# A change to a kernel

A Trainium2 kernel in raw Bass. Each change is traced through the code before it is run; then its result is given, and at the end why.

## The inputs

From the reference program:

~~~python
D_MODEL = 1024
BATCH = 1
SEQ = 1024
DEPTH = 1
HEAD_DIM = 64
D_ATTN = D_MODEL // 2
N_HEADS = D_ATTN // HEAD_DIM
DILATED_GROUPS = ((128, 1), (512, 4), (2048, 16))
N_GROUPS = len(DILATED_GROUPS)
N_QKV = 3 * N_GROUPS * N_HEADS * HEAD_DIM
D_HYENA = D_MODEL // 2
HYENA_ORDER = 2
FILTER_EMB = 33
FILTER_WIDTH = 64
DECAY_TARGET = 1e-2
FAST_DECAY_PCT = 0.3
SLOW_DECAY_PCT = 1.5
N_IN = N_QKV + D_ATTN + 3 * D_HYENA + D_HYENA + 2 * D_MODEL
DEEPNORM_ALPHA = (2 * DEPTH) ** 0.25
DEEPNORM_BETA = (8 * DEPTH) ** -0.25
LN_EPS = 1e-5
D_MIX = D_MODEL
SSM_WIDTH = D_MIX // 2
SSM_GROUP = 16
SSM_GROUPS = SSM_WIDTH // SSM_GROUP
SSM_STATE = 64
MLA_HEADS = 4
QK_NOPE = 128
QK_ROPE = 64
QK_DIM = QK_NOPE + QK_ROPE
V_HEAD = 128
MLA_WIDTH = MLA_HEADS * V_HEAD
Q_LORA = 256
KV_LORA = 128
PLE_DIM = 256
ROPE_THETA = 10000.0
Q_BLOCK = 128
RMS_EPS = 1e-6
DT_MIN = 1e-3
DT_MAX = 1e-1
MAX_POS_OFFSET = 4096
DEEPNORM_ALPHA_2 = (2 * DEPTH) ** 0.25
D_IN = sum(IN_SPLITS)
def setup_inputs(seed=0):
    out = dict(first_inputs(seed))
    for name, value in second_inputs(seed + 1).items():
        if name != "x":
            out[name + "_2"] = value
    return out
def setup_inputs(seed=0):
    import zlib
    import numpy as np
    out = dict(_drawn_inputs(seed))
    spreads = {}
    factors = {'b_ada': 4.304,
     'b_in': 5.459,
     'conv_b': 4.704,
     'filt_bias': 3.695,
     'b_out': 8.0,
     'ln_b': 5.656,
     'ln_emb_b_2': 2.901,
     'a_re_2': 64.0,
     'a_im_2': 64.0,
     'log_dt_2': 64.0,
     'b_re_2': 64.0,
     'b_im_2': 64.0,
     'c_re_2': 64.0,
     'c_im_2': 64.0,
     'w_glu_2': 7.655,
     'b_glu_2': 64.0,
     'q_norm_g_2': 8.0,
     'kv_norm_g_2': 8.0,
     'ln_b_2': 2.841}
    for name, (base, spread) in spreads.items():
        noise = np.random.default_rng([zlib.crc32(name.encode()), seed]).standard_normal(out[name].shape)
        drawn = base * np.exp(spread * noise) if base else spread * noise
        out[name] = __import__('jax').numpy.asarray(drawn.astype(out[name].dtype))
    for name, factor in factors.items():
        out[name] = (out[name] * factor).astype(out[name].dtype)
    return out
~~~

## The kernel

This version passes the check below. Parts that the changes do not touch are left out, as marked.

~~~python
import math
from contextlib import ExitStack
import numpy as np
import concourse.bass as bass
from concourse import mybir
fp32 = mybir.dt.float32
fp32r = mybir.dt.float32r
i32 = mybir.dt.int32
ALU = mybir.AluOpType
ACT = mybir.ActivationFunctionType
AX = mybir.AxisListType
P = 128
ARENA = 53200
S = 1024
D = 1024
KT = D // P
NT = S // P
HD = 64
CH = 512
# ... lines 20 to 80 left out
class Count:
    def __init__(self, sem):
        self.sem, self.n = sem, 0
    def by(self, ins):
        self.n += 1
        return ins.then_inc(self.sem, 1)
class Kernel:
    def __init__(self, nc, io):
        self.nc, self.io = nc, io
        self.ctx = ExitStack()
        self.A = self.ctx.enter_context(nc.sbuf_tensor("arena", [P, ARENA], fp32))
        self.base = nc.sbuf_base - ARENA * 4
        self.PS = self.ctx.enter_context(nc.psum_tensor("banks", [P, 8, 512], fp32))
        self.phase_sems = []
        self.out_done = self.ctx.enter_context(nc.semaphore("out_done"))
        self.wout_in = [self.ctx.enter_context(nc.semaphore(f"wout_in{k}")) for k in range(KT)]
# ... lines 97 to 102 stand in the diff
        return self.shaped(self.A[:, off:off + int(np.prod(dims))], dims)
    def part(self, name, off, *dims):
        n = int(np.prod(dims))
        assert off + n <= ARENA, (off, n)
        t = self.nc.alloc_sbuf_tensor_at(name, [P, n], fp32r, offset=self.base + 4 * off)
        return self.shaped(t[:, :], dims)
# ... lines 109 to 125 left out
    (lh, ll), (rh, rl) = lhs, rhs
    nc.tensor.matmul(out, ll, rh, start=start, stop=False)
    nc.tensor.matmul(out, lh, rl, start=False, stop=False)
    return nc.tensor.matmul(out, lh, rh, start=False, stop=stop)
# ... lines 130 to 132 left out
IDENT = 0
COLS1 = 128
COLS2 = COLS1 + 128
MODT = COLS2 + 64
GATE = MODT + 16
# ... lines 138 to 141 left out
HT = 1408
# ... lines 143 to 150 left out
MERGED, WRING = SLOT[5], SLOT[7]
# ... lines 152 to 157 left out
def reduced_sine_argument(nc, link, out, x, k, quarter=0.0, signal=None):
# ... lines 159 to 170 left out
def front(K):
    nc, io, PS = K.nc, K.io, K.PS
    flat = lambda banks: banks.rearrange("p a b -> p (a b)")
    tile = lambda slot, i, n=1: K.at(SLOT[slot] + CH * i, n * CH)
    def two(a, b):
        (sa, i), (sb, j) = a, b
        first, step = SLOT[sa] + CH * i, SLOT[sb] + CH * j - SLOT[sa] - CH * i
# ... lines 178 to 180 left out
    ident, cols1, cols2, modT, gate = K.at(IDENT, P), K.at(COLS1, N_COLS1), K.at(COLS2, 64), K.at(MODT, 16), K.at(GATE, D)
# ... lines 182 to 193 left out
    rows = K.at(o, 2, P); o += 2 * P
# ... lines 195 to 205 left out
    K.h_parts = [(K.part(f"h{c}_hi", HT_HI + 2 * S * c, 2, S), K.part(f"h{c}_rest", HT + 2 * S * c, 2, S)) for c in range(KT // 2)]
# ... lines 207 to 220 left out
    def inverse_tiles(l):
        slot, i = ((4, 4), (4, 6), (4, 0), (4, 2), (3, 0), (3, 2), (3, 4), (3, 6))[l]
# ... lines 223 to 228 left out
    with ExitStack() as ctx:
# ... lines 230 to 232 left out
        x_in, wada_in, mat_in, w_in = [s(f"x_in{i}") for i in range(4)], [s(f"wada_in{i}") for i in range(6)], [s(f"mat_in{n}") for n in range(8)], [s(f"w_in{b}") for b in range(2)]
        spill_out, h1_in = s("spill_out"), s("h1_in")
        order, rows_tr, rows_ready = s("order"), s("rows_tr"), s("rows_ready")
# ... lines 236 to 241 left out
        w_hi, w_rest, proj_mm, p_ready, conv_done, t_done, row_ready = s("w_hi"), s("w_rest"), s("proj"), s("p"), s("conv"), s("t"), s("row")
# ... lines 243 to 245 left out
        def _(sp):
            def load_w(T):
# ... lines 248 to 250 left out
                sp.dma_start(w_slots[:, T % 2, :].rearrange("p (k n) -> p k n", n=P), w[:, :, c0:c0 + P]).then_inc(w_in[T % 2], 16)
            def load_matrix(name, l):
                sp.dma_start(mats[:, l, :], io[name][l]).then_inc(mat_in[l], 16)
            sp.dma_start(ident, io["ident"]).then_inc(row1_in, 16)
# ... lines 255 to 263 left out
            sp.dma_start(rows[0:72, 0, :], io["b_in"].rearrange("o (n p) -> (o n) p", p=P)).then_inc(row0_in, 16)
            sp.dma_start(rows[72:108, 0, :], io["conv_w"].rearrange("o t (n p) -> (o t n) p", p=P)).then_inc(row0_in, 16)
            sp.dma_start(rows[108:120, 0, :], io["conv_b"].rearrange("o (n p) -> (o n) p", p=P)).then_inc(row0_in, 16)
# ... lines 267 to 277 left out
            sp.dma_start(gate_bias[0:1, :], io["b_ada"][0:1, 2 * D:3 * D]).then_inc(bias_in, 16)
# ... lines 279 to 316 left out
        def _(pool):
# ... lines 318 to 324 left out
            def rest(T):
                hi, lo = w_parts[T % 2]
                pool.wait_ge(w_hi, T + 1)
                nc.gpsimd.tensor_tensor(lo, w_slots[:, T % 2, :], hi.bitcast(fp32), ALU.subtract).then_inc(w_rest, 1)
# ... lines 329 to 341 left out
        def _(pe):
# ... lines 343 to 371 left out
            def modulation(pair):
# ... lines 373 to 375 left out
                if pair:
                    pe.wait_ge(mod_taken, 2 * pair)
# ... lines 378 to 396 left out
            def forward(g, l, base, first, ready, mm, loads):
# ... lines 398 to 401 left out
                ins = leaf_inputs(l, base, first)
# ... lines 403 to 407 left out
            def inverse(a, l):
# ... lines 409 to 411 left out
                H = spectrum(a, l)
# ... lines 413 to 423 left out
            def to_rows(T):
# ... lines 425 to 427 left out
                last.then_inc(t_done, 1)
# ... lines 429 to 453 left out
            nc.tensor.transpose(PS[:, 7, 128:256], rows[:, 1, :], ident).then_inc(rows_tr, 1)
# ... lines 455 to 460 left out
            nc.tensor.transpose(PS[:, 7, 0:128], rows[:, 0, :], ident).then_inc(rows_tr, 1)
# ... lines 462 to 496 left out
        def _(act):
            def decays(stage, t):
# ... lines 499 to 505 left out
                dst = late[:, t % 2] if stage else two((3, t), (4, t))
# ... lines 507 to 511 left out
            def modulation_rows(pair):
                act.wait_ge(mod_done, 2 * pair + 2)
                for e in range(2):
                    dst = mod[64 * e:64 * e + 1, pair * 512:(pair + 1) * 512] if pair < 2 else gate_row[64 * e:64 * e + 1, :]
                    nc.scalar.copy(dst, PS[64 * e:64 * e + 1, 2 + e, :]).then_inc(mod_taken, 1)
# ... lines 517 to 525 left out
            def round_h(h):
                for c in range(4):
                    half = slice(h * 512, (h + 1) * 512)
# ... lines 529 to 540 left out
            def take_rows(T):
                act.wait_ge(t_done, T + 1)
                dst, c = (z_rows if T < X1 else x1_rows), T % 4
# ... lines 544 to 548 left out
            def take_projection(T):
# ... lines 550 to 562 left out
                for h in range(2):
                    act.wait_ge(proj_mm, 2 * T + h + 1)
                    half = slice(h * 512, (h + 1) * 512)
                    src = PS[:, 2 * (T % 2) + h, :]
                    if T < GHY:
                        dst = ub if T < X2 else x2[:, T - X2, :]
# ... lines 569 to 571 left out
                    else:
                        t, dst = T - 16, pair_dest[T - 16][:, half]
                        if t in (1, 2, 4, 5, 7, 8):
                            src, dst = src.rearrange("p (n r) -> p r n", r=8), pair_dest[t].rearrange("p (r n) -> p r n", r=8)[:, :, 64 * h:64 * h + 64]
# ... lines 576 to 579 left out
            def take_inverse(a, l):
# ... lines 581 to 583 left out
                src, dst = PS[:, 4 + 2 * (l % 2):6 + 2 * (l % 2), :], inverse_tiles(l)
# ... lines 585 to 650 left out
        def _(dve):
            chain = Count(order)
            def link(ins, signal=None):
                signal = signal or chain
                signal.by(ins)
                dve.wait_ge(signal.sem, signal.n)
# ... lines 657 to 675 left out
            def reciprocals(h):
                part = slice(4 * h, 4 * h + 4)
# ... lines 678 to 721 left out
            def multiply(a, l):
                H = spectrum(a, l)
                hr, hi = H[:, 0, :], H[:, 1, :]
# ... lines 725 to 888 left out
V_JOBS = [list(range(g, min(g + 8, len(V_TILES)))) for g in range(0, len(V_TILES), 8)]
# ... lines 890 to 898 left out
VECS = 1408 + 64
def dilated_attention(K):
    nc, io, PS = K.nc, K.io, K.PS
# ... lines 902 to 910 left out
    nm = K.at(o, 2, 2); o += 4
    mx, den, d2 = (K.at(o + 16 * n, 8, 2) for n in range(3)); o += 48
# ... lines 913 to 920 left out
    sb = K.at(o, 2, 384); o += 768
# ... lines 922 to 925 left out
    pt = K.at(o, 2, 384); o += 768
# ... lines 927 to 929 left out
    hT, cols1, ident = K.at(HT, KT, S), K.at(COLS1, N_COLS1), K.at(IDENT, P)
# ... lines 931 to 966 left out
        rows = [("v", j + 1, n) for n in range(4)] if j + 1 < pairs else []
# ... lines 968 to 972 left out
    with ExitStack() as ctx:
        s = lambda n: K.sem("da_" + n)
        w_hi, w_rest, y_out = s("w_hi"), s("w_rest"), s("y_out")
        w_in, sel_in = [s(f"w_in{b}") for b in range(2)], s("sel_in")
        proj_mm, proj_ready, order = s("proj_mm"), s("proj_ready"), s("order")
        t_done, t_taken = s("t_done"), s("t_taken")
# ... lines 979 to 1168 left out
        def _(act):
# ... lines 1170 to 1177 left out
            def take_projection(n):
# ... lines 1179 to 1189 left out
                if by_residue(T):
                    src, dst = src.rearrange("p (n r) -> p r n", r=8), dest(T).rearrange("p (r n) -> p r n", r=8)[:, :, 64 * h:64 * h + 64]
# ... lines 1192 to 1284 left out
        def _(dve):
            chain = Count(order)
            diff, weighed, outputs = Count(comb_d), Count(wts_ready), Count(y_ready)
            def link(ins, signal=chain):
                signal.by(ins)
                dve.wait_ge(signal.sem, signal.n)
# ... lines 1291 to 1372 left out
            def branch_rest(raw, parts, n):
                hi, lo = parts[n % 2]
# ... lines 1375 to 1378 left out
            for m in range(32):
                k, half = m % 16 // 2, slice(m % 2 * 512, (m % 2 + 1) * 512)
# ... lines 1381 to 1397 left out
X2T = 11648
X2R = X2T + 8192
LATW = X2R
LAT = X2R + KT * 448
LATS = LAT + NT * 448
class RowNorm:
    def __init__(self, nc, dve, link, stat, var_signal, std_sem):
        self.nc, self.dve, self.link, self.stat, self.var, self.std = nc, dve, link, stat, var_signal, std_sem
    def __call__(self, row, gamma, beta, final=None):
# ... lines 1407 to 1415 left out
TC = 8
NCH = S // TC
# ... lines 1418 to 1420 left out
def output_and_states(K):
    nc, io, PS = K.nc, K.io, K.PS
# ... lines 1423 to 1426 left out
    gate, merged, ident, cols2 = K.at(GATE, D), K.at(MERGED, KT, S), K.at(IDENT, P), K.at(COLS2, 64)
# ... lines 1428 to 1455 left out
    K.x2_rows = nc.dram_tensor("x2_rows", (P, NT * D), fp32, kind="Internal").ap()
    over_c = lambda a: a.unsqueeze(2).to_broadcast([P, 16, 16])
    with ExitStack() as ctx:
        s = lambda n: K.sem("os_" + n)
        x_in, mm, t_read, x_used, order = [s("x_in0"), s("x_in1")], s("mm"), s("t_read"), s("x_used"), s("order")
# ... lines 1461 to 1466 left out
        v_mm, v_read, h_ready, y_mm, y_ready, gelu_done = s("v_mm"), s("v_read"), s("h"), s("y_mm"), s("y"), s("gelu")
        block = ctx.enter_context(nc.Block())
        @block.gpsimd
        def _(pool):
# ... lines 1471 to 1476 left out
        def _(sp):
# ... lines 1478 to 1481 left out
            def spill(r):
                sp.wait_ge(row_ready, r + 1)
                sp.dma_start(K.x2_rows[:, r * D:(r + 1) * D], x2r[:, r, :]).then_inc(rows_out, 16)
# ... lines 1485 to 1489 left out
            for n, name in enumerate(("c_re_2", "c_im_2")):
                rows = io[name][0].rearrange("(q g) c p -> (g c) q p", q=4)
                for dup in range(2):
                    sp.dma_start(craw[:, n, :, dup * 64:dup * 64 + 64], rows).then_inc(c_in, 16)
# ... lines 1494 to 1510 left out
        def _(pe):
            def out_rows(r):
                if r >= 2:
                    pe.wait_ge(t_read, r - 1)
                for k in range(KT):
                    if r == 0:
                        pe.wait_ge(K.wout_in[k], 16)
# ... lines 1518 to 1573 left out
            for n in range(8):
                pe.wait_ge(w_ready, n + 1)
                q, g2 = n // 2, n % 2
                half = slice(64 * g2, 64 * g2 + 64)
# ... lines 1578 to 1582 left out
            for n in range(8):
                pe.wait_ge(k_ready, n + 1)
                q, ri = n // 2, n % 2
                for i in range(4):
                    j = 4 * q + i
                    for g2 in range(2):
                        half = slice(64 * g2, 64 * g2 + 64)
                        last = nc.tensor.matmul(PS[half, n, i * P:(i + 1) * P], W[:, j, ri, half], U[:, g2, j, :], start=True, stop=True)
                last.then_inc(v_mm, 1)
# ... lines 1592 to 1601 left out
            for n in range(8):
# ... lines 1603 to 1605 left out
                half = slice(64 * g2, 64 * g2 + 64)
# ... lines 1607 to 1614 left out
        def _(act):
            def take_columns(r):
                for g in range(2):
                    n = 2 * r + g
                    act.wait_ge(tr, n + 1)
                    nc.scalar.copy(x2T[:, 4 * g:4 * g + 4, r:S:8], PS[:, 4 + n % 4, :].rearrange("p (a b) -> p a b", b=P)).then_inc(tr_taken, 1)
# ... lines 1621 to 1623 left out
            def take_inputs(t):
                act.wait_ge(xs_mm, t + 1)
                nc.scalar.copy(xs[:, :, t, :], PS[:, t % 6, :].rearrange("p (g c) -> p g c", c=16)).then_inc(xs_ready, 1)
# ... lines 1627 to 1644 left out
            for n in range(8):
# ... lines 1646 to 1648 left out
                nc.scalar.copy(U[:, n % 2, 4 * (n // 2):4 * (n // 2) + 4, :], PS[:, n, :].rearrange("p (a b) -> p a b", b=P)).then_inc(u_ready, 1)
            for n in range(8):
                act.wait_ge(w_tr, n + 1)
                nc.scalar.copy(W[:, 4 * (n // 2):4 * (n // 2) + 4, n % 2, :], PS[:, n, :].rearrange("p (a b) -> p a b", b=P)).then_inc(w_ready, 1)
            for n in range(8):
                act.wait_ge(k_mm, n + 1)
                nc.scalar.copy(Ksb[0:16, n % 2, 4 * (n // 2):4 * (n // 2) + 4, :], PS[0:16, n, :].rearrange("p (a b) -> p a b", b=P)).then_inc(k_ready, 1)
            act.wait_ge(rows_out, 16 * NT)
            for i in range(NT):
# ... lines 1658 to 1662 left out
                nc.scalar.copy(lat[:, i, :], PS[:, i % 2, 0:448]).then_inc(lat_ready, 1)
# ... lines 1664 to 1668 left out
        def _(dve):
            chain = Count(order)
            def link(ins, signal=chain):
                signal.by(ins)
                dve.wait_ge(signal.sem, signal.n)
# ... lines 1674 to 1714 left out
            def input_factors():
# ... lines 1716 to 1729 left out
                dve.wait_ge(order, chain.n)
            norm = RowNorm(nc, dve, link, stat, Count(var), std)
            rows, used, read = Count(row_ready), Count(x_used), Count(t_read)
            poles()
            dve.wait_ge(K.vec_in, 80)
            for r in range(NT):
# ... lines 1736 to 1744 left out
                row = x2r[:, r, :]
# ... lines 1746 to 1762 left out
            dve.wait_ge(order, chain.n)
# ... lines 1764 to 1781 left out
            for q in range(4):
                js = slice(4 * q, 4 * q + 4)
                dve.wait_ge(v_mm, 2 * q + 2)
                vr, vi = (PS[:, 2 * q + ri, :].rearrange("p (a b) -> p a b", b=NCH) for ri in range(2))
                c, sn_ = Tc[:, js, :], Ts[:, js, :]
                for n, (a, b) in enumerate(((vr, c), (vi, sn_), (vi, c), (vr, sn_))):
                    ins = nc.vector.tensor_tensor(tmp[:, n, :, :], a, b, ALU.mult)
                    if n < 3:
                        chain.by(ins)
                    else:
                        ins.then_inc(v_read, 1)
# ... lines 1793 to 1802 left out
                dve.wait_ge(order, chain.n)
# ... lines 1804 to 1807 left out
                dve.wait_ge(order, chain.n)
# ... lines 1809 to 1813 left out
            for n in range(8):
                q, g2 = n // 2, n % 2
                dve.wait_ge(y_mm, n + 1)
                for i in range(4):
                    g = 2 * (4 * q + i) + g2
                    dst = xs[:, g, :, :]
                    src = PS[:, n, i * P:(i + 1) * P].rearrange("p (t c) -> p t c", c=16)
                    last = nc.vector.tensor_tensor(dst, dst, src, ALU.add)
                last.then_inc(y_ready, 1)
CQT, CKVT, KRT, YMT = VECS, VECS + 2048, VECS + 3072, VECS + 4096
# ... lines 1824 to 1833 stand in the diff
    o = ROPE + 1536
    ss = K.at(LATS, NT, 2)
    rinv, posr, posf, pcol = K.at(o + 16, NT, 2), K.at(o + 32, P), K.at(o + 160, P), K.at(o + 288, NT)
    invf = K.at(o + 296, 32)
    assert o + 328 <= X2T
    yg, ygT, ysT, gmT = K.at(YG, TC, CH), K.at(YGT, 4, S), K.at(YST, 4, S), K.at(GMT, 4, S)
    sg = K.at(YG, 2, 512)
    ang, kk = K.at(YG + 1024, NT, 32), K.at(YG + 1280, NT, 32)
    red, t1, t2 = K.at(YG + 1792, NT, 32), K.at(YG + 2048, NT, 32), K.at(YG + 2304, NT, 32)
    w_slots, wglu = K.at(SECW, 2, KT * P), K.at(SECW + 2 * KT * P, 4, CH)
    o = SECW + 2 * KT * P + 4 * CH
    w_parts = [(K.part(f"p2_w{j}_hi", o + j * KT * P, KT * P), K.part(f"p2_w{j}_rest", SECW + j * KT * P, KT * P)) for j in range(2)]
# ... lines 1846 to 1851 left out
    with ExitStack() as ctx:
        s = lambda n: K.sem("p2_" + n)
        glu_in, w_in, small_in, order = s("glu_in"), [s("w_in0"), s("w_in1")], s("small_in"), s("order")
        y_tr, y_taken, proj_mm, proj_ready, pos_ready, pos_tr = (s(n) for n in ("y_tr", "y_taken", "proj_mm", "proj", "posf", "pos_tr"))
        glu_mm, glu_sig, ys_ready, pos_taken, arg_ready, trig_ready, ms_ready, rms_ready = (s(n) for n in ("glu_mm", "glu_sig", "ys", "pos_taken", "arg", "trig", "ms", "rms"))
        rows_ready, l_tr, l_taken, sig_used = s("rows"), s("l_tr"), s("l_taken"), s("sig_used")
        x_hi, x_rest, w_hi, w_rest = s("x_hi"), s("x_rest"), s("w_hi"), s("w_rest")
        block = ctx.enter_context(nc.Block())
        @block.sync
        def _(sp):
            sp.dma_start(posr[0:NT, :].bitcast(i32), io["positions_2"].rearrange("o (i p) -> (o i) p", p=P)).then_inc(small_in, 16)
            sp.dma_start(invf, bcast_rows(io["inv_freq"])).then_inc(small_in, 16)
            for T in range(8):
                if T >= 2:
                    sp.wait_ge(proj_mm, 2 * (T - 1))
# ... lines 1867 to 1872 stand in the diff
                pool.wait_ge(w_hi, T + 1)
                hi, lo = w_parts[T % 2]
                nc.gpsimd.tensor_tensor(lo, w_slots[:, T % 2, :], hi.bitcast(fp32), ALU.subtract).then_inc(w_rest, 1)
        @block.tensor
        def _(pe):
            for n in range(8):
                c, h = n // 2, n % 2
                for i in range(4):
                    last = nc.tensor.transpose(PS[:, n, i * P:(i + 1) * P], yg[:, 4 * h + i, c * P:(c + 1) * P], ident)
# ... lines 1882 to 1884 left out
            nc.tensor.transpose(PS[:, 7, 0:NT], posf[0:NT, :], ident[0:NT, 0:NT]).then_inc(pos_tr, 1)
# ... lines 1886 to 1909 left out
            for n in range(8):
                c, h = n // 2, n % 2
                if n >= 4:
                    pe.wait_ge(l_taken, n - 3)
# ... lines 1914 to 1918 left out
        def _(act):
            for n in range(8):
                c, h = n // 2, n % 2
                act.wait_ge(y_tr, n + 1)
                dst = ygT[:, c, :].rearrange("p (n t) -> p t n", t=TC)[:, 4 * h:4 * h + 4, :]
                nc.scalar.copy(dst, PS[:, n, :].rearrange("p (a b) -> p a b", b=P)).then_inc(y_taken, 1)
            def round_weights(T):
                act.wait_ge(w_in[T % 2], 16 * (T // 2 + 1))
                nc.scalar.copy(w_parts[T % 2][0], w_slots[:, T % 2, :]).then_inc(w_hi, 1)
            round_weights(0)
            for k in range(KT):
                nc.scalar.copy(x_parts[k][0], x2T[:, k, :]).then_inc(x_hi, 1)
            round_weights(1)
            def take_projection(n):
# ... lines 1933 to 1936 left out
                dst = (ysT if T < 4 else gmT)[:, T % 4, h * 512:(h + 1) * 512]
                nc.scalar.activation(dst, PS[:, 4 + h, :], ACT.Silu).then_inc(proj_ready, 1)
# ... lines 1939 to 1947 left out
                c, h = n // 2, n % 2
                act.wait_ge(glu_mm, n + 1)
                if n >= 2:
                    act.wait_ge(ys_ready, n - 1)
                nc.scalar.activation(sg[:, n % 2, :], PS[:, 6 + h, :], ACT.Sigmoid, bias=cols2[:, 32 + c:33 + c]).then_inc(glu_sig, 1)
                take_projection(8 + n)
# ... lines 1954 to 1960 stand in the diff
        def _(dve):
            chain = Count(order)
            def link(ins, signal=chain):
                signal.by(ins)
                dve.wait_ge(signal.sem, signal.n)
            def tt(out, a, b, op, signal=chain):
# ... lines 1967 to 1973 left out
            for k in range(KT):
                hi, lo = x_parts[k]
                dve.wait_ge(x_hi, k + 1)
                nc.vector.tensor_tensor(lo, x2T[:, k, :], hi.bitcast(fp32), ALU.subtract).then_inc(x_rest, 1)
# ... lines 1978 to 1987 left out
            for out, a, b, op in ((0, cos, sin, ALU.subtract), (32, sin, cos, ALU.add)):
                tt(t1, k1, a, ALU.mult)
                tt(t2, k2, b, ALU.mult)
                tt(kr2[:, :, out:out + 32], t1, t2, op)
# ... lines 1992 to 1994 left out
            for n, (a, b) in enumerate(((0, 256), (256, 384))):
                tt(lat[:, :, a:b], lat[:, :, a:b], rinv[:, :, n:n + 1].to_broadcast([P, NT, b - a]), ALU.mult,
                   chain if n == 0 else Count(rows_ready))
            for n in range(8):
                c, h = n // 2, n % 2
                dve.wait_ge(proj_ready, n + 1)
                d, y = ysT[:, c, h * 512:(h + 1) * 512], ygT[:, c, h * 512:(h + 1) * 512]
# ... lines 2002 to 2027 stand in the diff
            first_job[step - 1] = len(t_jobs)
            t_jobs += [("p", step - 1, b0, min(b0 + 4, i + 1)) for b0 in range(0, i + 1, 4)]
        if step >= 2 and units[step - 2][1] == NT - 1:
# ... lines 2031 to 2093 stand in the diff
                    pe.wait_ge(t_taken, g - 1)
                for b in range(b0, b1):
# ... lines 2096 to 2101 stand in the diff
                if 1 <= step <= len(units):
                    u = step - 1
                    pe.wait_ge(exp_done, u + 1)
                    for g in range(first_job[u], after_unit(u)):
                        transposes(g)
                if step >= 2:
                    u = step - 2
                    h, i = units[u]
                    pe.wait_ge(t_taken, after_unit(u))
                    if u >= 2:
                        pe.wait_ge(o_ready, u - 1)
                    for b in range(i + 1):
                        last = nc.tensor.matmul(PS[:, 6 + u % 2, 0:P], pt[:, u % 2, b * P:(b + 1) * P], vr[:, b, h * P:(h + 1) * P],
                                                start=(b == 0), stop=(b == i))
                    last.then_inc(pv_done, 1)
                    if i == NT - 1:
# ... lines 2118 to 2130 stand in the diff
                    n = (i + 1) * P
                    act.wait_ge(nm_ready, step + 1)
                    nc.scalar.activation(sb[:, step % 2, 0:n], sb[:, step % 2, 0:n], ACT.Exp, bias=nm[:, step:step + 1], scale=QK_SCALE,
                                         accum_out=l[:, step:step + 1]).then_inc(exp_done, 1)
                if step >= 2:
                    u = step - 2
                    h, i = units[u]
                    act.wait_ge(pv_done, u + 1)
                    act.wait_ge(rl_ready, u + 1)
# ... lines 2140 to 2145 stand in the diff
            def link(ins, signal=chain):
                signal.by(ins)
                dve.wait_ge(signal.sem, signal.n)
            for i in range(NT):
                dve.wait_ge(r_mm, i + 1)
                x = PS[:, 4 + i % 4, 0:256].rearrange("p (h e) -> p h e", h=4)
                c, sn = (a[:, i, :].unsqueeze(1).to_broadcast([P, 4, 32]) for a in (cos, sin))
# ... lines 2153 to 2167 stand in the diff
                src = PS[:, 4 + g % 2, 0:dst.shape[1]]
                if gate is None:
                    nc.vector.tensor_copy(dst, src).then_inc(t_taken, 1)
                else:
                    nc.vector.tensor_tensor(dst, src, gate, ALU.mult).then_inc(t_taken, 1)
            for step in range(len(units) + 2):
                if step < len(units):
                    h, i = units[step]
                    n = (i + 1) * P
                    dve.wait_ge(s_done, step + 1)
                    if step >= 2:
                        dve.wait_ge(t_done, after_unit(step - 2))
                    src = PS[:, 2 * (step % 2):2 * (step % 2) + 2, :].rearrange("p a b -> p (a b)")[:, 0:n]
                    nc.vector.tensor_tensor_reduce(out=sb[:, step % 2, 0:n], in0=src, in1=causal[:, S - n:S], scale=1.0, scalar=-3e38,
                                                   op0=ALU.add, op1=ALU.max, accum_out=mx[:, step:step + 1]).then_inc(s_taken, 1)
                    dve.wait_ge(s_taken, step + 1)
                    nc.vector.tensor_scalar(nm[:, step:step + 1], mx[:, step:step + 1], -QK_SCALE, None, ALU.mult).then_inc(nm_ready, 1)
                if 1 <= step <= len(units):
# ... lines 2186 to 2188 left out
                    for g in range(first_job[u], after_unit(u)):
                        _, _, b0, b1 = t_jobs[g]
                        take(g, pt[:, u % 2, b0 * P:b1 * P])
                    dve.wait_ge(exp_done, u + 1)
                    nc.vector.reciprocal(rl[:, u:u + 1], l[:, u:u + 1]).then_inc(rl_ready, 1)
                if step >= 2 and units[step - 2][1] == NT - 1:
# ... lines 2195 to 2200 stand in the diff
    x2r = K.at(X2T, NT, D)
    sources = [YST, YST + 2 * S, YMT, YMT + 2 * S]
    raw = [(K.at(place, 2, S), K.at(X2R + 2 * D * i, 2, D)) for i, place in enumerate(sources)]
    y_parts = [(K.part(f"so_y{i}_hi", GMT + 2 * S * i, 2, S), K.part(f"so_y{i}_rest", place, 2, S)) for i, place in enumerate(sources)]
    o_parts = [(K.part(f"so_o{i}_hi", YG + 2 * D * i, 2, D), K.part(f"so_o{i}_rest", X2R + 2 * D * i, 2, D)) for i in range(4)]
    o = GMT + 4 * 2 * S
    places = [o + D * i for i in range(3)] + [VECS + D * i for i in range(4)] + [ROPE]
    assert o + 3 * D <= ARENA and VECS + 4 * D <= YMT and YST + 4 * S <= GMT
    wpg = [K.at(place, D) for place in places]
    g_parts = [(K.part(f"so_g{k}_hi", YG + D * k, D), K.part(f"so_g{k}_rest", place, D)) for k, place in enumerate(places)]
    stat = K.at(ROPE + D, 16)
    prow, pT, wpp, vec = K.at(X2R, NT, 256), K.at(X2R + 2048, 2, NT, P), K.at(X2R + 4096, 2, D), K.at(X2R + 6144, 2, D)
# ... lines 2213 to 2216 left out
    with ExitStack() as ctx:
        s = lambda n: K.sem("so_" + n)
        wpp_in, p_in, vec_in, order, hi_ready, rest_ready, g_hi, g_rest = (s(n) for n in ("wpp_in", "p_in", "vec_in", "order", "hi", "rest", "g_hi", "g_rest"))
# ... lines 2220 to 2224 left out
        def _(pool):
            for r in range(NT):
                pool.dma_start(x2r[:, r, :], K.x2_rows[:, r * D:(r + 1) * D]).then_inc(row_in[r], 16)
        @block.sync
        def _(sp):
# ... lines 2230 to 2241 left out
        def _(pe):
# ... lines 2243 to 2299 left out
        def _(act):
            for i in range(4):
                nc.scalar.copy(y_parts[i][0], raw[i][0]).then_inc(hi_ready, 1)
                nc.scalar.copy(o_parts[i][0], raw[i][1]).then_inc(hi_ready, 1)
            def round_columns(r):
                act.wait_ge(ut, r + 1)
                nc.scalar.copy(u_parts[r % 2][0], flat(PS[:, 2 * (r % 2):2 * (r % 2) + 2, :])).then_inc(u_hi, 1)
            act.wait_ge(mix, NT)
            for k in range(KT):
# ... lines 2309 to 2311 left out
                nc.scalar.copy(g_parts[k][0], wpg[k]).then_inc(g_hi, 1)
            round_columns(1)
            for n in range(4):
                act.wait_ge(p_tr, n + 1)
                nc.scalar.copy(pT[:, n // 2, 4 * (n % 2):4 * (n % 2) + 4, :], PS[:, 6 + n % 2, :].rearrange("p (a b) -> p a b", b=P)).then_inc(p_taken, 1)
# ... lines 2317 to 2326 left out
        def _(dve):
            chain = Count(order)
            def link(ins, signal=chain):
                signal.by(ins)
                dve.wait_ge(signal.sem, signal.n)
            norm = RowNorm(nc, dve, link, stat, Count(var), std)
            u, used, rows = Count(u_ready), Count(pp_used), Count(row_ready)
            for i in range(4):
                for j, (hi, lo) in enumerate((y_parts[i], o_parts[i])):
                    dve.wait_ge(hi_ready, 2 * i + j + 1)
                    nc.vector.tensor_tensor(lo, raw[i][j], hi.bitcast(fp32), ALU.subtract).then_inc(rest_ready, 1)
# ... lines 2338 to 2341 left out
            def rest_of_columns(r):
                hi, lo = u_parts[r % 2]
                dve.wait_ge(u_hi, r + 1)
                nc.vector.tensor_tensor(lo, flat(PS[:, 2 * (r % 2):2 * (r % 2) + 2, :]), hi.bitcast(fp32), ALU.subtract).then_inc(u_rest, 1)
            for k in range(KT):
                if k == 1:
                    rest_of_columns(0)
                hi, lo = g_parts[k]
                dve.wait_ge(g_hi, k + 1)
                nc.vector.tensor_tensor(lo, wpg[k], hi.bitcast(fp32), ALU.subtract).then_inc(g_rest, 1)
# ... lines 2352 to 2362 left out
    K = Kernel(nc, io)
# ... lines 2364 to 2370 left out
        for step in steps:
# ... lines 2372 to 2382 left out
    arrays, io = {}, {}
# ... lines 2384 to 2386 left out
        io[name] = nc.dram_tensor(f"in_{name}", a.shape, mybir.dt.from_np(a.dtype), kind="ExternalInput").ap()
# ... lines 2388 to 2391 left out
~~~

## The check

Each version is built for the chip and then run in the instruction-level simulator with its race detector on. The run must end, and the outputs must be finite and agree with the reference within bounds. A version can fail by a data race, a semaphore race, a deadlock, NaN or inf, wrong values, a read of memory that it has not written, or a refusal by the build. The simulator fills memory that was never written with NaN and refuses most reads of bytes that still belong to an earlier tile.

## Change 1, to the kernel above

~~~diff
--- before.py
+++ after.py
@@ -97,6 +97,7 @@
         self.yhy_out = self.ctx.enter_context(nc.semaphore("yhy_out"))
         self.branches = nc.dram_tensor("branches", (2, P, 4 * S), fp32, kind="Internal").ap()
         self.vec_in = self.ctx.enter_context(nc.semaphore("vec_in"))
+        self.up_in = self.ctx.enter_context(nc.semaphore("up_in"))
         self.dist_in = self.ctx.enter_context(nc.semaphore("dist_in"))
     def at(self, off, *dims):
         assert off + int(np.prod(dims)) <= ARENA, (off, dims)
@@ -1824,10 +1825,11 @@
 ROPE = VECS + 8192
 YG, YGT, YST, GMT, SECW = 28032, 32128, 36224, 40320, 44416
 RMS_EPS = 1e-6
+W_UQ, W_UK, W_UV = SECW + 7248, LATS + 400, LATW + 3072
 def project_second(K):
     nc, io, PS = K.nc, K.io, K.PS
     ident, cols2, x2T = K.at(IDENT, P), K.at(COLS2, 64), K.at(X2T, KT, S)
-    cqT, ckvT, krT = K.at(CQT, 2, S), K.at(CKVT, S), K.at(KRT, S)
+    cqT, ckvT, kr_parts = K.at(CQT, 2, S), K.at(CKVT, S), K.part("p2_kr", KRT, S)
     lat = K.at(LAT, NT, 448)
     cos, sin = K.at(ROPE, NT, 32), K.at(ROPE + 256, NT, 32)
     kr2 = K.at(ROPE + 512, NT, P)
@@ -1867,6 +1869,11 @@
                 sp.dma_start(w_slots[:, T % 2, :].rearrange("p (k n) -> p k n", n=P), w[:, :, col_of(T):col_of(T) + P]).then_inc(w_in[T % 2], 16)
                 if T == 1:
                     sp.dma_start(wglu, io["w_glu_2"][0].rearrange("(k p) n -> p k n", p=P)).then_inc(glu_in, 16)
+                if T == 4:
+                    wukv = io["w_ukv_2"][0].rearrange("p (h two n) -> p two h n", h=4, two=2)
+                    sp.dma_start(K.at(W_UQ, 2, 768), io["w_uq_2"][0].rearrange("(k p) n -> p k n", p=P)).then_inc(K.up_in, 16)
+                    sp.dma_start(K.at(W_UK, 4, P), wukv[:, 0, :, :]).then_inc(K.up_in, 16)
+                    sp.dma_start(K.at(W_UV, 4, P), wukv[:, 1, :, :]).then_inc(K.up_in, 16)
         @block.gpsimd
         def _(pool):
             for T in range(8):
@@ -1954,7 +1961,7 @@
             for n in range(8):
                 c, h = n // 2, n % 2
                 act.wait_ge(l_tr, n + 1)
-                dst = (cqT[:, c, :] if c < 2 else ckvT if c == 2 else krT)[:, h * 512:(h + 1) * 512]
+                dst = (cqT[:, c, :] if c < 2 else ckvT if c == 2 else kr_parts)[:, h * 512:(h + 1) * 512]
                 scale = cols2[:, 36 + c:37 + c] if c < 3 else 1.0
                 nc.scalar.activation(dst, PS[:, n % 4, :], ACT.Copy, scale=scale).then_inc(l_taken, 1)
         @block.vector
@@ -2002,26 +2009,33 @@
                 tt(d, d, y, ALU.mult)
                 dve.wait_ge(glu_sig, n + 1)
                 nc.vector.tensor_tensor(d, d, sg[:, n % 2, :], ALU.mult).then_inc(ys_ready, 1)
+            for h in range(2):
+                dve.wait_ge(l_taken, 7 + h)
+                rows = kr_parts[64:128, h * 512:(h + 1) * 512]
+                link(nc.vector.tensor_tensor(rows, PS[64:128, 2 + h, :], rows.bitcast(fp32), ALU.subtract))
 MLA_HEADS, ROPE_D = 4, 64
 QK_SCALE = 192 ** -0.5
 def latent_attention(K):
     nc, io, PS = K.nc, K.io, K.PS
     ident = K.at(IDENT, P)
-    cqT, ckvT, krT, ymT, gmT = K.at(CQT, 2, S), K.at(CKVT, S), K.at(KRT, S), K.at(YMT, 4, S), K.at(GMT, 4, S)
+    cqT, ckvT, kr_parts, ymT, gmT = K.at(CQT, 2, S), K.at(CKVT, S), K.part("ml_kr", KRT, S), K.at(YMT, 4, S), K.at(GMT, 4, S)
     cos, sin = K.at(ROPE, NT, 32), K.at(ROPE + 256, NT, 32)
-    knT, qnT = K.at(X2T, 4, S), K.at(X2T + 4096, 4, S)
+    o = ROPE + 512
+    orow = K.at(o, NT, P); o += NT * P
+    mx, nm, l, rl = (K.at(o + 32 * n, 32) for n in range(4))
+    assert o + 128 <= X2T
+    def slot(name, base, step):
+        return [(K.part(f"ml_{name}{j}_hi", base + step * j, S), K.part(f"ml_{name}{j}_rest", base + step * j + S, S)) for j in range(2)]
+    qn, kn, qr = slot("qn", X2T, 4 * S), slot("kn", X2T + 2 * S, 4 * S), slot("qr", SECW, 2 * S)
     vr = K.at(YG, NT, CH)
-    wuq, wukv = K.at(YG + 4096, 2, 4, 192), K.at(YG + 4096 + 1536, 4, 256)
-    causal = K.at(YG + 4096 + 2560, S)
-    qrT = K.at(SECW, 2, S)
-    sb, pt = K.at(SECW + 2048, 2, S), K.at(SECW + 4096, 2, S)
-    orow = K.at(SECW + 6144, NT, P)
-    rope_rows = K.at(SECW + 2048, NT, 4, 64)
-    t1, t2 = K.at(SECW + 4096, 4, 32), K.at(SECW + 4096 + P, 4, 32)
-    o = SECW + 7168
-    mx, nm, l, rl = K.at(o, 32), K.at(o + 32, 32), K.at(o + 64, 32), K.at(o + 96, 32)
+    wuq, wuk, wuv = K.at(W_UQ, 2, 4, 192), K.at(W_UK, 4, P), K.at(W_UV, 4, P)
+    causal, sb, pt = K.at(YGT, S), K.at(YGT + S, 2, S), K.at(SECW + 4 * S, 2, S)
+    rope_rows = [K.at(YGT + 3 * S, NT, 2, 64), K.at(SECW + 6 * S, NT, 2, 64)]
+    t1, t2 = K.at(SECW + 4 * S, 4, 32), K.at(SECW + 4 * S + P, 4, 32)
+    assert SECW + 7 * S <= W_UQ and W_UQ + 1536 <= ARENA
     units = [(h, i) for h in range(MLA_HEADS) for i in range(NT)]
-    t_jobs, first_job, out_job = [], {}, {}
+    UPS = 6
+    t_jobs, first_job, out_job, up_job = [("x", 0, n, 0) for n in range(UPS)], {}, {}, {(0, n): n for n in range(UPS)}
     for step in range(len(units) + 2):
         if 1 <= step <= len(units):
             h, i = units[step - 1]
@@ -2031,63 +2045,85 @@
             h = units[step - 2][0]
             out_job[h] = len(t_jobs)
             t_jobs += [("o", h, 0, 4), ("o", h, 4, 8)]
+        if step < len(units) and units[step][0] + 1 < MLA_HEADS and units[step][1] < UPS:
+            h, i = units[step]
+            up_job[h + 1, i] = len(t_jobs)
+            t_jobs += [("x", h + 1, i, 0)]
     after_unit = lambda u: first_job[u] + (units[u][1] + 4) // 4
+    def next_up(step):
+        if step < len(units):
+            h, i = units[step]
+            return up_job.get((h + 1, i))
+        return None
+    def up_parts(h, n):
+        hi, lo = (qn, kn, qr)[n // 2][h % 2]
+        cols = slice(n % 2 * 512, n % 2 * 512 + 512)
+        return hi[:, cols], lo[:, cols]
     with ExitStack() as ctx:
         s = lambda n: K.sem("ml_" + n)
         wout_in = s("wout_in")
-        w_in, causal_in, order = s("w_in"), s("causal_in"), s("order")
-        up_mm, up_ready, r_mm, r_ready, rt, rt_ready = s("up_mm"), s("up"), s("r_mm"), s("r"), s("rt"), s("rt_ready")
+        causal_in, order = s("causal_in"), s("order")
+        v_mm, v_ready, r_mm, r_ready, up_hi = s("v_mm"), s("v"), s("r_mm"), s("r"), s("up_hi")
         s_done, s_taken, nm_ready, exp_done, t_done, t_taken, pv_done, o_ready, rl_ready = (s(n) for n in ("s", "s_taken", "nm", "exp", "t", "t_taken", "pv", "o", "rl"))
         block = ctx.enter_context(nc.Block())
         @block.sync
         def _(sp):
-            sp.dma_start(wuq, io["w_uq_2"][0].rearrange("(k p) (h n) -> p k h n", p=P, h=4)).then_inc(w_in, 16)
-            sp.dma_start(wukv, io["w_ukv_2"][0].rearrange("p (h n) -> p h n", h=4)).then_inc(w_in, 16)
             sp.dma_start(causal, io["causal"]).then_inc(causal_in, 16)
-            sp.dma_start(K.at(X2R, KT, D), io["w_out_2"][0].rearrange("(k p) n -> p k n", p=P)).then_inc(wout_in, 16)
-            sp.wait_ge(wout_in, 16)
+            w_out = io["w_out_2"][0].rearrange("(k p) n -> p k n", p=P)
+            sp.dma_start(K.at(X2R, 3, D), w_out[:, 0:3, :]).then_inc(wout_in, 16)
+            sp.dma_start(K.at(X2R + 4 * D, 3, D), w_out[:, 4:7, :]).then_inc(wout_in, 16)
+            sp.wait_ge(v_mm, NT)
+            sp.dma_start(K.at(X2R + 3 * D, D), w_out[:, 3, :]).then_inc(wout_in, 16)
+            sp.wait_ge(t_done, up_job[MLA_HEADS - 1, 3] + 1)
+            sp.dma_start(K.at(X2R + 7 * D, D), w_out[:, 7, :]).then_inc(wout_in, 16)
+            sp.wait_ge(wout_in, 64)
         @block.tensor
         def _(pe):
-            pe.wait_ge(w_in, 32)
+            pe.wait_ge(K.up_in, 48)
             for i in range(NT):
                 if i >= 4:
                     pe.wait_ge(r_ready, i - 3)
                 for c in range(2):
                     last = nc.tensor.matmul(PS[:, 4 + i % 4, 0:256], cqT[:, c, i * P:(i + 1) * P], wuq[:, c, :, 128:192], start=(c == 0), stop=(c == 1))
                 last.then_inc(r_mm, 1)
-            for n in range(24):
-                kind, a, h = n // 8, (n % 8) // 2, n % 2
-                if n >= 4:
-                    pe.wait_ge(up_ready, n - 3)
-                out = PS[:, n % 4, :]
-                if kind == 0:
-                    for c in range(2):
-                        last = nc.tensor.matmul(out, wuq[:, c, a, 0:128], cqT[:, c, h * 512:(h + 1) * 512], start=(c == 0), stop=(c == 1))
-                elif kind == 1:
-                    last = nc.tensor.matmul(out, wukv[:, a, 0:128], ckvT[:, h * 512:(h + 1) * 512], start=True, stop=True)
-                else:
-                    last = nc.tensor.matmul(out, ckvT[:, (n % 8) * P:(n % 8 + 1) * P], wukv[:, :, 128:256], start=True, stop=True)
-                last.then_inc(up_mm, 1)
-            pe.wait_ge(r_ready, NT)
-            for n in range(4):
-                pair, h = n // 2, n % 2
-                for i in range(4):
-                    last = nc.tensor.transpose(PS[:, 4 + n, i * P:(i + 1) * P], rope_rows[:, 4 * h + i, 2 * pair:2 * pair + 2, :], ident)
-                last.then_inc(rt, 1)
-            pe.wait_ge(up_ready, 24)
-            pe.wait_ge(rt_ready, 4)
+            for i in range(NT):
+                if i >= 4:
+                    pe.wait_ge(v_ready, i - 3)
+                nc.tensor.matmul(PS[:, i % 4, :], ckvT[:, i * P:(i + 1) * P], wuv, start=True, stop=True).then_inc(v_mm, 1)
             def scores(u):
                 h, i = units[u]
+                if i == 0:
+                    pe.wait_ge(t_taken, up_job[h, UPS - 1] + 1)
                 if u >= 2:
                     pe.wait_ge(s_taken, u - 1)
-                half = slice(64 * (h % 2), 64 * (h % 2) + 64)
+                rows = slice(i * P, (i + 1) * P)
+                (nh, nl), (kh, kl), (rh, rl) = qn[h % 2], kn[h % 2], qr[h % 2]
                 n = (i + 1) * P
                 for c in range(0, n, 512):
-                    e = min(n, c + 512)
+                    e = max(min(n, c + 512), c + 256)
                     out = PS[:, 2 * (u % 2) + c // 512, 0:e - c]
-                    nc.tensor.matmul(out, qnT[:, h, i * P:(i + 1) * P], knT[:, h, c:e], start=True, stop=False)
-                    last = nc.tensor.matmul(out, qrT[half, h // 2, i * P:(i + 1) * P], krT[half, c:e], start=False, stop=True)
+                    nc.tensor.matmul(out, nl[:, rows], kh[:, c:e], start=True, stop=False)
+                    nc.tensor.matmul(out, nh[:, rows], kl[:, c:e], start=False, stop=False)
+                    nc.tensor.matmul(out, rl[0:64, rows], kr_parts[0:64, c:e], start=False, stop=False)
+                    nc.tensor.matmul(out, rh[:, rows], kr_parts[:, c:e], start=False, stop=False)
+                    last = nc.tensor.matmul(out, nh[:, rows], kh[:, c:e], start=False, stop=True)
                 last.then_inc(s_done, 1)
+            def project_up(g):
+                _, h, n, _ = t_jobs[g]
+                if g >= 2:
+                    pe.wait_ge(t_taken, g - 1)
+                out, cols = PS[:, 4 + g % 2, :], slice(n % 2 * 512, n % 2 * 512 + 512)
+                if n < 2:
+                    for c in range(2):
+                        last = nc.tensor.matmul(out, wuq[:, c, h, 0:128], cqT[:, c, cols], start=(c == 0), stop=(c == 1))
+                elif n < 4:
+                    last = nc.tensor.matmul(out, wuk[:, h, :], ckvT[:, cols], start=True, stop=True)
+                else:
+                    for i in range(4):
+                        row = rope_rows[h // 2][:, 4 * (n % 2) + i, h % 2, :]
+                        for half in (slice(0, 64), slice(64, 128)):
+                            last = nc.tensor.matmul(PS[half, 4 + g % 2, i * P:(i + 1) * P], row, ident, start=True, stop=True)
+                last.then_inc(t_done, 1)
             def transposes(g):
                 kind, which, b0, b1 = t_jobs[g]
                 if g >= 2:
@@ -2096,6 +2132,10 @@
                     src = sb[:, which % 2, b * P:(b + 1) * P] if kind == "p" else orow[:, b, :]
                     last = nc.tensor.transpose(PS[:, 4 + g % 2, (b - b0) * P:(b - b0 + 1) * P], src, ident)
                 last.then_inc(t_done, 1)
+            pe.wait_ge(r_ready, NT)
+            pe.wait_ge(v_ready, NT)
+            for g in range(UPS):
+                project_up(g)
             for step in range(len(units) + 2):
                 if step < len(units):
                     scores(step)
@@ -2118,13 +2158,19 @@
                         pe.wait_ge(o_ready, u + 1)
                         for g in range(out_job[h], out_job[h] + 2):
                             transposes(g)
+                if next_up(step) is not None:
+                    project_up(next_up(step))
         @block.scalar
         def _(act):
-            for n in range(24):
-                kind, a, h = n // 8, (n % 8) // 2, n % 2
-                act.wait_ge(up_mm, n + 1)
-                dst = vr[:, n % 8, :] if kind == 2 else (qnT, knT)[kind][:, a, h * 512:(h + 1) * 512]
-                nc.scalar.copy(dst, PS[:, n % 4, :]).then_inc(up_ready, 1)
+            for i in range(NT):
+                act.wait_ge(v_mm, i + 1)
+                nc.scalar.copy(vr[:, i, :], PS[:, i % 4, :]).then_inc(v_ready, 1)
+            def round_up(g):
+                _, h, n, _ = t_jobs[g]
+                act.wait_ge(t_done, g + 1)
+                nc.scalar.copy(up_parts(h, n)[0], PS[:, 4 + g % 2, :]).then_inc(up_hi, 1)
+            for g in range(UPS):
+                round_up(g)
             for step in range(len(units) + 2):
                 if step < len(units):
                     h, i = units[step]
@@ -2140,6 +2186,8 @@
                     if h >= 1:
                         act.wait_ge(t_done, out_job[h - 1] + 2)
                     nc.scalar.activation(orow[:, i, :], PS[:, 6 + u % 2, 0:P], ACT.Copy, scale=rl[:, u:u + 1]).then_inc(o_ready, 1)
+                if next_up(step) is not None:
+                    round_up(next_up(step))
         @block.vector
         def _(dve):
             chain = Count(order)
@@ -2153,15 +2201,22 @@
                 for out, a, b, op in ((0, c, sn, ALU.subtract), (32, sn, c, ALU.add)):
                     link(nc.vector.tensor_tensor(t1, x[:, :, 0:32], a, ALU.mult))
                     link(nc.vector.tensor_tensor(t2, x[:, :, 32:64], b, ALU.mult))
-                    ins = nc.vector.tensor_tensor(rope_rows[:, i, :, out:out + 32], t1, t2, op)
-                    if out:
-                        ins.then_inc(r_ready, 1)
-                        dve.wait_ge(r_ready, i + 1)
-                    else:
-                        link(ins)
-            for n in range(4):
-                dve.wait_ge(rt, n + 1)
-                nc.vector.tensor_copy(qrT[:, n // 2, (n % 2) * 512:(n % 2 + 1) * 512], PS[:, 4 + n, :]).then_inc(rt_ready, 1)
+                    for pair in range(2):
+                        ins = nc.vector.tensor_tensor(rope_rows[pair][:, i, :, out:out + 32], t1[:, 2 * pair:2 * pair + 2, :], t2[:, 2 * pair:2 * pair + 2, :], op)
+                        if out and pair:
+                            ins.then_inc(r_ready, 1)
+                        else:
+                            chain.by(ins)
+                    dve.wait_ge(order, chain.n)
+                dve.wait_ge(r_ready, i + 1)
+            def rest_of_up(g):
+                _, h, n, _ = t_jobs[g]
+                dve.wait_ge(up_hi, UPS * h + n + 1)
+                hi, lo = up_parts(h, n)
+                half = slice(0, 64 if n >= 4 else P)
+                nc.vector.tensor_tensor(lo[half, :], PS[half, 4 + g % 2, :], hi[half, :].bitcast(fp32), ALU.subtract).then_inc(t_taken, 1)
+            for g in range(UPS):
+                rest_of_up(g)
             dve.wait_ge(causal_in, 16)
             def take(g, dst, gate=None):
                 dve.wait_ge(t_done, g + 1)
@@ -2195,6 +2250,8 @@
                     h = units[step - 2][0]
                     for n, g in enumerate(range(out_job[h], out_job[h] + 2)):
                         take(g, ymT[:, h, n * 512:(n + 1) * 512], gmT[:, h, n * 512:(n + 1) * 512])
+                if next_up(step) is not None:
+                    rest_of_up(next_up(step))
 def second_output(K):
     nc, io, PS = K.nc, K.io, K.PS
     ident = K.at(IDENT, P)
~~~

### Trace

1. Hunks in order.
- Kernel: semaphore `up_in`.
- Constants `W_UQ`, `W_UK`, `W_UV`. `krT` becomes the fp32r part `p2_kr`.
- SP at `T == 4`: three weight DMAs onto `K.up_in`.
- ACT: destination of n = 6, 7 is `kr_parts`. DVE: a subtract into rows 64:128.
- Attention layout: `orow` and the statistics move under X2T; two-slot `qn`, `kn`, `qr`; `rope_rows` split in two; `t_jobs` gains "x" jobs.
- SP: w_out in four DMAs, final wait 64.
- PE: v stage on banks 0-3, five-product scores, `project_up` on banks 4-5. ACT: `v_ready`, `round_up`. DVE: split rope writes, `rest_of_up`.

2. Addresses. YG=28032, YGT=32128, YST=36224, SECW=44416, X2T=11648, X2R=LATW=19840, LAT=23424, LATS=27008. W_UQ = 51664, end 53200 = ARENA exactly. W_UK = 27408..27920, below YG. W_UV = 22912..23424, ending at LAT. `ss` holds 27008..27024, and `w_parts` hi ends at 50560. `x_parts` is defined in left-out lines 1846-1851, so whether it avoids 22912 and 51664 cannot be read. The printed views do not touch the new ranges.

3. Attention layout. qn/kn fill 11648..19840. qr fills 44416..48512, pt 48512..50560, rope_rows[1] 50560..51584, then W_UQ. causal 32128..33152, sb ..35200, rope_rows[0] ..36224 = YST, which stays live and untouched. orow 10176..11200, statistics ..11328 < X2T. t1/t2 sit in pt, whose first write follows the rope stage on DVE. Nothing live overlaps.

4. Weight loads. `w_ukv_2` is viewed as (h two n) with n=128: k is two=0 and v is two=1, matching the former 0:128 and 128:256. `K.at(W_UQ, 2, 768)` is reread as (2,4,192), the same bytes. Three DMAs give 48, and PE waits `K.up_in` 48, the full total.

5. kr. ACT n=6, 7 writes banks 2, 3 to both column halves and raises `l_taken` to 7, 8. DVE waits 7+h and reads PS[64:128, 2+h], the same bank, after ACT has finished with it. Rows 64:128 hold the duplicate kr in the earlier design, since the old scores read `krT[half]`. They become kr minus hi. Input and output coincide element by element, and only one input is in PSUM. `link` waits for completion. Every row is written before the next phase reads it as `ml_kr`, at the same address and dtype.

6. w_out DMAs over live weights? Slots 0-2 end at 22912, just before W_UV; slots 4-6 are 23936..27008. Slot 3 covers W_UV and waits `v_mm` 8. Slot 7 covers W_UK and waits `t_done` for up_job[3,3]+1, the last `wuk` reader. PE completes in program order, so those waits cover the reads and, through PE's wait, the earlier weight DMAs. 4×16 = 64 matches.

7. Rope on DVE. For i=0, out=0: both pair writes go through `chain.by` and are awaited by `order`. For out=32: pair 0 is on chain, pair 1 on r_ready, and both are awaited before t1 is rewritten. Could PE see pair 0 unfinished at r_ready 8? The Trainium skill's ScalarE/VectorE queues are strict FIFO (PSUM page), and pair 0 precedes the incrementing instruction; besides, the printed `last.then_inc(y_ready, 1)` pattern relies on that. Shapes are [P,2,32] in the pair writes.

8. Job order. Jobs 0..5 are head 0. Step 0 adds g=6 for (1,0). Step 1: p job g=7, x job g=8. Step 9 (head 1, i=1): p jobs for unit 8, o jobs for head 0, then x (2,1). PE issues p transposes, PV, o transposes, `project_up`; DVE takes p, o, then `rest_of_up`. Both follow list order. At (3,*) no x jobs exist and `next_up` gives None, as `up_job` has no head 4.

9. Banks 4-5. Job g waits `t_taken` g-1, which covers job g-2 in the same bank. In an x job ACT reads first; DVE waits `up_hi` 6h+n+1. For (1,0) that is 7, and ACT's seventh increment is that job. ACT and DVE therefore never read the bank together. First entry to bank 4 follows r_ready 8; scores enter banks 0-3 after v_ready 8. The v stage at i=4 reuses bank 0 after v_ready 1.

10. Are slots overwritten while read? Head 2 parts go to slot 0 during head 1. ACT waits `t_done` of a job PE issues after scores(8), so all head 0 scores are complete. DVE writes lo after ACT. Scores at (h,0) wait `t_taken` up_job[h,5]+1, three steps after that job.

11. Deadlock? In step k PE issues scores(k), ACT makes exp(k) from nm(k), and DVE needs s_done(k) before takes of k-1. `project_up` at k needs only jobs before it in the list; those of step k DVE takes after exp(k-1) and o_ready; ACT reaches those before `round_up`. PE's wait at (h,0) needs DVE through (h-1,5), all fed by issued PE work. No cycle appears. DVE lines 2186-2188 are left out.

12. Scores. n=128: e = 256, 256 columns of kh and kr_parts, all written. n=640: second chunk 512..768 into 256 columns of the next bank. DVE reads only 0:n. rh carries q hi in both halves, so rh·kr_parts gives hi·hi plus hi·rest; rl[0:64]·kr hi adds the third product. rl rows 64:128 are unwritten and unread. `start` is on the first product only, `stop` on the last. Inner `rl` is local to `scores`.

13. Rope job. lhsT is row [128,64], rhs is ident, output [64,128] at partition 0 or 64: the transpose placed twice. n=4 takes tiles 0-3, n=5 takes 4-7. Heads map to h//2 and h%2. Each `start=True` clears the bank bits on its own quadrants, but nothing accumulates there. The outputs fill all 512 columns on 128 partitions before ACT copies them.

14. Forecast. No fault is found in the printed lines. The riskiest new access is the slot 7 DMA over W_UK, closed by `sp.wait_ge(t_done, up_job[MLA_HEADS - 1, 3] + 1)`. The remaining risk lies in the hidden `x_parts` placement beside the early loads, which would appear as wrong values or a race. A pass is the expected result.

Verdict before the run: it passes the check (chance of passing: 84 in 100).

### Result

The version read memory that it had not written, or went out of bounds.

~~~text
RuntimeError: Attempt to read data for sbuf tensor ml_kr_12226 (id: 54) accessed memory that's potentially conflicting with
  - p2_kr_11349 (line 108, 
~~~

## Trying a fix

The message refuses a read through `ml_kr_12226` (id 54) because its bytes conflict with `p2_kr_11349`. Line 108 belongs to the latter; in the changed file it is the `alloc_sbuf_tensor_at` line of `part`. The text after it is cut. `project_second` allocates "p2_kr" at KRT and ACT and DVE write it. `latent_attention` then calls `K.part("ml_kr", KRT, S)`, which makes a second tensor there. Nothing writes that one, so the first `scores` product with `kr_parts` reads bytes owned by the other. Equal address and dtype, which step 5 relied on, do not make it one tensor. The changed `cqT, ckvT, kr_parts, ymT, gmT` line set this off. The repair must hand the written tensor on, as `K.h_parts` is stored. The other new parts are written under the handle that reads them.

~~~diff
--- before.py
+++ after.py
@@ -1831,4 +1831,5 @@
     ident, cols2, x2T = K.at(IDENT, P), K.at(COLS2, 64), K.at(X2T, KT, S)
     cqT, ckvT, kr_parts = K.at(CQT, 2, S), K.at(CKVT, S), K.part("p2_kr", KRT, S)
+    K.kr_parts = kr_parts
     lat = K.at(LAT, NT, 448)
     cos, sin = K.at(ROPE, NT, 32), K.at(ROPE + 256, NT, 32)
@@ -2019,5 +2020,5 @@
     nc, io, PS = K.nc, K.io, K.PS
     ident = K.at(IDENT, P)
-    cqT, ckvT, kr_parts, ymT, gmT = K.at(CQT, 2, S), K.at(CKVT, S), K.part("ml_kr", KRT, S), K.at(YMT, 4, S), K.at(GMT, 4, S)
+    cqT, ckvT, kr_parts, ymT, gmT = K.at(CQT, 2, S), K.at(CKVT, S), K.kr_parts, K.at(YMT, 4, S), K.at(GMT, 4, S)
     cos, sin = K.at(ROPE, NT, 32), K.at(ROPE + 256, NT, 32)
     o = ROPE + 512
~~~

The score products now read the tensor that ACT and DVE wrote, and nothing printed writes KRT in between, so the conflict goes. No address, count or wait changes. The v stage and the first up jobs come before the refused read, so their weights were readable. What remains is a fault after the first scores, in slot reuse, the late w_out loads or the values; the printed waits cover these, so a pass is likely. Chance of passing: 88 in 100.

The patched version passed the check.

The pass confirms that reading through `K.kr_parts` ends the refusal and that no second fault lay behind it. The patched version was not run on a chip. Address, dtype, instructions and waits stay as they were, so the patch only quiets the check. It gives up no overlap and no part of the change. No other printed part needs the same mend: `qn`, `kn` and `qr` are written and read within one function.

## Why change 1 failed

The rule comes from the check: most reads are refused where their bytes still belong to another tensor, and each call of `part` makes a new tensor through `alloc_sbuf_tensor_at`. By the code, both names give the same address and the same fp32r dtype, so a chip would find the bytes that the earlier phase wrote. The earlier kernel was protected because `krT` was `K.at(KRT, S)` in both functions, a view of the single `arena` tensor.

The trace in hindsight. Step 5 went wrong. It closed with "Every row is written before the next phase reads it as `ml_kr`, at the same address and dtype", taking equal addresses for equal ownership. Following the name `ml_kr` to its first writer would have found none. Of the new parts, `kr_parts` alone is carried from one function to the next.

Step 14 then put the remaining risk on the placement of `x_parts` and never on this handover.

Step 7 also leaned partly on the strict FIFO queue for the completion of pair 0 as PE sees it. The stronger closing line is `dve.wait_ge(order, chain.n)`: for every tile but the last it runs before later increments of `r_ready`. For the last tile, the first jobs that read `rope_rows` are g = 4 and 5, and they wait for `t_taken` 3 and 4. DVE raises those counts in `rest_of_up`, after its last `dve.wait_ge(order, chain.n)`, so the semaphores order that tile as well and the queue argument was not needed.

To carry over. When a buffer is written in one place and read in another and is a separately allocated tensor, check that the reader uses the very tensor that the writer filled. A second allocation at the same address is allowed, but this check refuses most reads through it while the bytes still belong to the first.
